# A change to a kernel

A Trainium2 kernel in raw Bass. Each change is traced through the code before it is run; then its result is given, and at the end why.

## The inputs

From the reference program:

~~~python
D_MODEL = 2048
BATCH = 1
SEQ = 256
DEPTH = 2
N_EVEN = (DEPTH + 1) // 2
N_ODD = DEPTH // 2
D_FF = 4 * D_MODEL
HEAD_DIM = 128
ROT_DIM = HEAD_DIM // 4
ROPE_THETA = 500000.0
D_RNN = D_MODEL // 2
RNN_BLOCKS = 16
RNN_BLOCK_W = D_RNN // RNN_BLOCKS
CONV_W = 4
RG_C = 8.0
H_DIL = (D_MODEL - D_RNN) // HEAD_DIM
D_DIL = H_DIL * HEAD_DIM
DIL_PATTERNS = ((128, 1), (512, 4), (2048, 16))
H_DIFF = D_MODEL // (2 * HEAD_DIM)
D_DIFF = H_DIFF * 2 * HEAD_DIM
EVEN_IN = 2 * D_RNN + 3 * D_DIL
ODD_IN = 3 * D_DIFF
BLK = 128
ALPHA = (2 * DEPTH) ** 0.25
BETA = (8 * DEPTH) ** -0.25
LN_EPS = 1e-5
RMS_EPS = 1e-5
NEG = -1e30
kernel_name = 'hybrid_rglru_dilated_diffattn_trunk'
_drawn_inputs = setup_inputs
def setup_inputs(seed: int = 0) -> dict:
    key = jax.random.key(seed)
    ks = jax.random.split(key, 24)
    f32 = jnp.float32
    def nrm(k, shape, scale):
        return jax.random.normal(k, shape, f32) * scale
    u = jax.random.uniform(ks[9], (N_EVEN, D_RNN), f32, 0.9, 0.999)
    sg = u ** (1.0 / RG_C)
    rg_lambda = jnp.log(sg) - jnp.log1p(-sg)
    return {
        'x': nrm(ks[0], (BATCH, SEQ, D_MODEL), 1.0),
        'positions': jnp.broadcast_to(jnp.arange(SEQ, dtype=jnp.int32), (BATCH, SEQ)),
        'ev_w_in': nrm(ks[1], (N_EVEN, D_MODEL, EVEN_IN), D_MODEL ** -0.5),
        'ev_conv_w': nrm(ks[2], (N_EVEN, CONV_W, D_RNN), CONV_W ** -0.5),
        'ev_conv_b': nrm(ks[3], (N_EVEN, D_RNN), 0.01),
        'ev_gate_a_w': nrm(ks[4], (N_EVEN, RNN_BLOCKS, RNN_BLOCK_W, RNN_BLOCK_W), RNN_BLOCK_W ** -0.5),
        'ev_gate_a_b': nrm(ks[5], (N_EVEN, D_RNN), 0.01),
        'ev_gate_x_w': nrm(ks[6], (N_EVEN, RNN_BLOCKS, RNN_BLOCK_W, RNN_BLOCK_W), RNN_BLOCK_W ** -0.5),
        'ev_gate_x_b': nrm(ks[7], (N_EVEN, D_RNN), 0.01),
        'ev_rg_lambda': rg_lambda,
        'ev_w_out': nrm(ks[8], (N_EVEN, D_RNN + D_DIL, D_MODEL), (D_RNN + D_DIL) ** -0.5 * BETA),
        'od_w_in': nrm(ks[10], (N_ODD, D_MODEL, ODD_IN), D_MODEL ** -0.5),
        'od_lambda_q1': nrm(ks[11], (N_ODD, HEAD_DIM), 0.1),
        'od_lambda_k1': nrm(ks[12], (N_ODD, HEAD_DIM), 0.1),
        'od_lambda_q2': nrm(ks[13], (N_ODD, HEAD_DIM), 0.1),
        'od_lambda_k2': nrm(ks[14], (N_ODD, HEAD_DIM), 0.1),
        'od_subln_g': 1.0 + nrm(ks[15], (N_ODD, 2 * HEAD_DIM), 0.02),
        'od_w_out': nrm(ks[16], (N_ODD, D_DIFF, D_MODEL), D_DIFF ** -0.5 * BETA),
        'ln_mix_g': 1.0 + nrm(ks[17], (DEPTH, D_MODEL), 0.02),
        'ln_mix_b': nrm(ks[18], (DEPTH, D_MODEL), 0.01),
        'ln_mlp_g': 1.0 + nrm(ks[19], (DEPTH, D_MODEL), 0.02),
        'ln_mlp_b': nrm(ks[20], (DEPTH, D_MODEL), 0.01),
        'mlp_w1': nrm(ks[21], (DEPTH, D_MODEL, D_FF), D_MODEL ** -0.5),
        'mlp_w2': nrm(ks[22], (DEPTH, D_FF, D_MODEL), D_FF ** -0.5 * BETA),
    }
def setup_inputs(seed=0):
    import zlib
    import numpy as np
    out = dict(_drawn_inputs(seed))
    spreads = {}
    factors = {'ev_conv_b': 8.0,
     'ev_gate_a_b': 64.0,
     'ev_gate_x_b': 64.0,
     'od_lambda_q1': 3.934,
     'od_lambda_q2': 64.0,
     'od_lambda_k2': 64.0,
     'od_subln_g': 27.005,
     'ln_mix_b': 3.41,
     'ln_mlp_b': 3.488}
    for name, (base, spread) in spreads.items():
        noise = np.random.default_rng([zlib.crc32(name.encode()), seed]).standard_normal(out[name].shape)
        drawn = base * np.exp(spread * noise) if base else spread * noise
        out[name] = __import__('jax').numpy.asarray(drawn.astype(out[name].dtype))
    for name, factor in factors.items():
        out[name] = (out[name] * factor).astype(out[name].dtype)
    return out
~~~

## The kernel

This version passes the check below. Parts that the changes do not touch are left out, as marked.

~~~python
from contextlib import ExitStack
import numpy as np
import concourse.bass as bass
from concourse import mybir
F32 = mybir.dt.float32
F32R = mybir.dt.float32r
I32 = mybir.dt.int32
ALU = mybir.AluOpType
ACT = mybir.ActivationFunctionType
AX = mybir.AxisListType
P = 128
S = 256
TOK = S // P
D = 2048
KT = D // P
# ... lines 16 to 18 left out
HD = 128
ROT = HD // 4
ROPE_THETA = 500000.0
H_DIL = 8
# ... lines 23 to 29 left out
CK = 2
CN = 512
BLK = 8
PAIRS = BLK // 2
NRAW = 8
NSPL = 4
EVEN_IN_COLS = (4, 6, 8, 5, 7, 9, 2, 0, 3, 1)
B_EIN = 0
B_EOUT = B_EIN + len(EVEN_IN_COLS)
B_M0 = B_EOUT + D // CN
B_OIN = B_M0 + 2 * (D_FF // CN)
B_OOUT = B_OIN + 3 * (D // CN)
B_M1 = B_OOUT + D // CN
# ... lines 43 to 48 stand in the diff
NQ = P // QUAD
N_EOUT = 0
N_M0 = 3
N_OOUT = N_M0 + 4 * FB - 1
N_M1 = N_OOUT + 3
# ... lines 54 to 60 stand in the diff
EVEN_PAIRS = ((4, 5), (0, 1), (2, 3), (6, 7))
ODD_PAIRS = ((0, 1), (2, 3), (4, 5), (6, 7))
# ... lines 63 to 67 left out
LN_PIECES = ((0, 256), (256, 1024), (1024, D))
K_ID, K_EVEN, K_ODD, K_INV, K_SGN, K_EPS, K_W = 0, 128, 512, 896, 897, 898, 899
# ... lines 70 to 86 left out
    def step(self, instruction):
        instruction.then_inc(self.sem, 1)
        self.n += 1
    def settle(self, engine):
        engine.wait_ge(self.sem, self.n + self.loop)
def build(nc, x, positions, ev_w_in, ev_conv_w, ev_conv_b, ev_gate_a_w, ev_gate_a_b, ev_gate_x_w,
# ... lines 93 to 99 left out
    w_m1, w_m2 = [tiles(mlp_w1[i]) for i in range(2)], [tiles(mlp_w2[i]) for i in range(2)]
    with ExitStack() as ctx:
# ... lines 102 to 105 left out
        ps = ctx.enter_context(nc.psum_tensor("ps", [P, 8, 512], F32))
        xT = sb("xT", [P, KT, 2, S], F32R)
        yT = sb("yT", [P, KT, 2, S], F32R)
        res = sb("res", [P, TOK, D])
        raw = sb("raw", [P, NRAW, CK, CN])
        w_hi = sb("w_hi", [P, NSPL, CK, CN], F32R)
        w_lo = sb("w_lo", [P, NSPL, CK, CN], F32R)
# ... lines 113 to 115 left out
        ks = sb("ks", [P, 4, S])
        vs = sb("vs", [P, TOK, CN])
        sm = sb("sm", [P, 2, 3 * P])
        late = sb("late", [P, 2048])
# ... lines 120 to 125 left out
        stats = sb("stats", [P, TOK, 4, 6])
        mv = sb("mv", [P, TOK, 2])
        tiny = sb("tiny", [P, 64])
        sp_k = sb("sp_k", [P, 4, FT_RNN])
        ident = cst[:, K_ID:K_ID + P]
        gain_bias = rg[:, 0:4].rearrange("p a b s -> p (a b s)").rearrange("p (g n) -> p g n", g=2)
        x_rnn, x_conv, gate_r, gate_i, rnn_t, gate_a = (rg[:, n] for n in range(6))
        gates_w = late[:].rearrange("p (g f d) -> p g f d", g=2, f=FT_RNN)
        probs = late[:, 0:6 * P].rearrange("p (h n) -> p h n", h=2)
# ... lines 135 to 140 stand in the diff
        hidden = qs[:].rearrange("p a s -> p (a s)").rearrange("p (n f i) -> p f n i", f=4, i=QUAD)
        ln_par, rnn_par = rg[:, 0, 0, 0:P], rg[0:64, 0, 1, 0:P]
        pos, ang, turns = (rg[0:ROT, 1, n] for n in range(3))
        lam_vec = rg[:, 2]
        std, rstd, shift = (tiny[:, 2 * n:2 * n + 2] for n in range(3))
        eps = cst[:, K_EPS:K_EPS + 1]
# ... lines 147 to 152 left out
        s_raw = [sem(f"raw_pair_{n}_loaded") for n in range(PAIRS)]
        s_hi, s_lo, s_used = sem("w_hi_made"), sem("w_lo_made"), sem("chunk_multiplied")
        s_half = sem("first_half_of_turned_block")
        s_cross, s_turned, s_roped = sem("cross_copied"), sem("turned_half_read"), sem("rotated")
        s_tok0, s_added = sem("last_chunk_token_tile_0"), sem("natural_added")
# ... lines 158 to 167 left out
        s_nact, s_ndve = sem("normalised_by_scalar"), sem("normalised_by_vector")
        s_tr, s_lnx, s_xhi, s_xlo = (sem("x_tiles_turned"), sem("ln_applied"), sem("x_hi_made"),
                                     sem("x_lo_made"))
        s_scaled, s_gained = sem("input_scaled"), sem("residual_gained")
        s_bn, s_k8, s_var, s_std, s_shift = (
            sem("block_statistics"), sem("softplus_made"), sem("variance"),
            sem("std"), sem("shift"))
# ... lines 175 to 188 left out
        s_dve, s_pool = sem("vector_step"), sem("gpsimd_step")
# ... lines 190 to 195 stand in the diff
        def ln_cols(n, kt):
            at = 64 * (n % 2) + 16 * (n // 2) + kt
# ... lines 198 to 205 stand in the diff
            for k in range(BLK):
                cols = slice(k * CK * P, (k + 1) * CK * P)
                sp.dma_start(res[:, :, cols], xv[:, :, cols]).then_inc(s_x[k], 16)
                first = w_ein[k // 2, EVEN_IN_COLS[0]][:, k % 2 * CK:k % 2 * CK + CK]
                sp.dma_start(raw[:, k], first).then_inc(s_first[k], 16)
            sp.dma_start(cst[:, P:K_W], consts[:, P:K_W]).then_inc(s_cst, 16)
# ... lines 212 to 217 left out
            def mlp(layer, b0):
                def up(blk, b):
                    for q in range(PAIRS):
                        load(blk, q, w_m1[layer][q, b])
                def move_hidden(b):
                    sp.wait_ge(s_block_tr, b + (layer * FB + 1))
# ... lines 224 to 227 left out
                def down(blk, b):
                    for q in range(PAIRS):
# ... lines 230 to 236 stand in the diff
                down(b0 + 2 * FB - 1, FB - 1)
            load_out(EVEN_OUT, B_EOUT, w_eout)
# ... lines 239 to 254 left out
        def _(pool):
# ... lines 256 to 277 left out
                    pool.dma_start(gain_bias[:, i], row.partition_broadcast(P)[:, 0, :]).then_inc(s_gb, 16)
# ... lines 279 to 285 stand in the diff
        @block.scalar
        def _(act):
            def split_hi(blk, k):
                if isinstance(blk, int) and blk * BLK + k < BLK:
                    act.wait_ge(s_first[k], 16)
                else:
                    act.wait_ge(s_raw[k % NRAW // 2], (blk + k // BLK) * 16)
# ... lines 293 to 298 stand in the diff
                    act.wait_ge(s_roped, roped)
                elif not isinstance(t, int) or t > 0:
                    act.wait_ge(s_turned, t * 2)
                nc.scalar.activation(cross[:, 0:2], ps[:, 0:2, S:2 * S], ACT.Copy).then_inc(s_cross, 1)
                act.wait_ge(s_used, (blk + 1) * BLK)
                nc.scalar.activation(cross[:, 2:4], ps[:, 2:4, S:2 * S], ACT.Copy).then_inc(s_cross, 1)
# ... lines 305 to 327 stand in the diff
                    split_hi(B_EIN, j)
# ... lines 329 to 333 left out
            def lead(n, blk):
                x_hi(n, 0)
                for j in range(1, 3):
                    split_hi(blk, j + 1)
                    x_hi(n, j)
                for j in range(3, 8):
# ... lines 340 to 351 stand in the diff
                if n == 3:
                    act.wait_ge(s_gb, 128)
# ... lines 354 to 366 stand in the diff
                    normalise(0, LN_PIECES[2:])
            def exps(idx, views):
                act.wait_ge(s_neg, idx + 1)
                for view, a, b in views:
                    ins = nc.scalar.activation(view, view, ACT.Exp, bias=neg_max[:, a, b:b + 1],
# ... lines 372 to 428 left out
            def even_events(c):
# ... lines 430 to 443 left out
                for g in range(2):
# ... lines 445 to 457 left out
                    if r == 18:
# ... lines 459 to 469 stand in the diff
                    if dst is hT:
                        act.wait_ge(s_used, last_down(b))
                    nc.scalar.activation(dst[:, :, 0].rearrange("p f (n i) -> p f n i", i=QUAD), hidden,
                                         ACT.Copy).then_inc(s_hhi, 1)
# ... lines 474 to 480 stand in the diff
                        split_hi(blk, k)
# ... lines 482 to 510 left out
            def odd_events(k, idx, kt):
                if k == 4:
                    odd_exps(idx)
                if k == 7:
                    odd_exps(idx + 1)
                if k == 10:
                    copy_pT(idx, 6)
                if k == 12:
                    squares(idx, 7)
                if k == 13:
                    copy_pT(idx + 1, 6)
                if k == 15:
                    odd_yhi(idx, 7, kt)
                if k == 16:
                    squares(idx + 1, 6)
                if k == 19:
                    odd_yhi(idx + 1, 6, kt + 2)
# ... lines 528 to 534 left out
            with act.Fori(0, GROUPS - 1) as g:
                blk = g * 3 + (B_OIN + 3)
                for k in range(2, 26):
                    split_hi(blk, k)
                    odd_events(k, g * 2 + 8, g * 4)
                    if k == 9:
                        copy_cross(blk, g * 2 + (T_OIN + 2), roped=g * 2 + 6)
# ... lines 542 to 551 stand in the diff
            def turned_chunk(blk, k, t):
                pe.wait_ge(s_lo, blk * BLK + (k + 1))
                def high(f, i):
                    both = xT[:, CK * k + i].rearrange("p h s -> p (h s)")
# ... lines 556 to 571 left out
            def natural_chunk(blk, k, pair, src, kt, start, stop):
                pe.wait_ge(s_lo, blk * BLK + (k + 1))
                for tok in range(TOK):
                    toks, bank = slice(tok * P, tok * P + P), ps[:, pair[tok]]
                    for i in range(CK):
                        hi, lo = w_hi[:, k % NSPL, i], w_lo[:, k % NSPL, i]
                        nc.tensor.matmul(bank, src[:, kt + i, 0, toks], hi, start=(start and i == 0), stop=False)
                        nc.tensor.matmul(bank, src[:, kt + i, 0, toks], lo, start=False, stop=False)
                        ins = nc.tensor.matmul(bank, src[:, kt + i, 1, toks], hi, start=False,
                                               stop=(stop and i == CK - 1))
                ins.then_inc(s_used, 1)
            def natural_end(blk, src, steps):
                for tok in range(TOK):
                    toks = slice(tok * P, tok * P + P)
                    for k, (bank, kt, start, stop) in enumerate(steps, BLK - len(steps)):
                        if tok == 0:
                            pe.wait_ge(s_lo, blk * BLK + (k + 1))
                        for i in range(CK):
                            hi, lo = w_hi[:, k % NSPL, i], w_lo[:, k % NSPL, i]
                            out = ps[:, bank + tok]
                            nc.tensor.matmul(out, src[:, kt + i, 0, toks], hi, start=(start and i == 0), stop=False)
                            nc.tensor.matmul(out, src[:, kt + i, 0, toks], lo, start=False, stop=False)
                            ins = nc.tensor.matmul(out, src[:, kt + i, 1, toks], hi, start=False,
                                                   stop=(stop and i == CK - 1))
                        if tok == 1:
                            ins.then_inc(s_used, 1)
# ... lines 598 to 617 stand in the diff
            def first_chunk():
                pe.wait_ge(s_xlo, 1)
                pe.wait_ge(s_hi, 1)
                for i in range(CK):
                    both = xT[:, i].rearrange("p h s -> p (h s)")
                    for f in range(4):
                        nc.tensor.matmul(ps[:, f], w_hi[:, 0, i, f * P:f * P + P], both, start=i == 0, stop=False)
                pe.wait_ge(s_lo, 1)
                for i in range(CK):
                    for f in range(4):
# ... lines 628 to 634 stand in the diff
                    turn_x(0, 0)
                    keep_busy(5)
                    turn_x(0, 1)
# ... lines 638 to 653 stand in the diff
            def scores(idx, q, k, bank):
                nc.tensor.matmul(ps[:, bank, 0:P], qs[:, q, 0:P], ks[:, k, 0:P], start=True, stop=True)
                return nc.tensor.matmul(ps[:, bank, P:3 * P], qs[:, q, P:S], ks[:, k], start=True, stop=True)
            def turn_probs(src, bank):
                for b in range(3):
                    ins = nc.tensor.transpose(ps[:, bank, b * P:b * P + P], src[:, b * P:b * P + P], ident)
# ... lines 660 to 692 left out
            def even_events(c):
                for s0, h0 in SLOTS:
                    s, r = divmod(c - s0, 3)
                    if 0 <= s <= 4:
                        if r == 0 and s > 0:
                            even_turn(h0 + s - 1)
                        if r == 0 and s < 4:
                            even_scores(h0 + s)
                        if r == 2 and s > 0:
                            even_pv(h0 + s - 1)
                for g in range(2):
                    if c - RG_AT[g] in (2, 5):
                        gate_products(g, (c - RG_AT[g]) // 5)
# ... lines 706 to 721 left out
            for n, (nb, kp, first, last) in enumerate(EVEN_OUT):
                if n == 0:
                    pe.wait_ge(s_v, 2)
                    pe.wait_ge(s_ylo, H_DIL)
# ... lines 726 to 729 left out
                if kp == 2 and nb == 0:
# ... lines 731 to 741 stand in the diff
                    for k in range(BLK):
                        natural_chunk(blk, k, (0, 1), xT, CK * k, k == 0, k == BLK - 1)
                def down(blk, b, src=hT, whole=4):
                    pe.wait_ge(s_hlo, b + (h0 + 1))
                    for k in range(2 * whole):
                        nb, half = divmod(k, 2)
                        if half == 0:
                            pe.wait_ge(s_added, b * 4 + (n0 + nb - 1))
                        if k == 6 and src is hT:
                            pe.wait_ge(s_block_tr, b + (h0 + 2))
                        natural_chunk(blk, k, ((4, 5), (6, 7))[nb % 2], src, CK * half, half == 0, half == 1)
                    if whole < 4:
# ... lines 754 to 760 stand in the diff
                down(b0 + 2 * FB - 1, FB - 1, hT_last, whole=3 if n == 0 else 2)
            mlp(0, B_M0, N_M0)
# ... lines 763 to 789 left out
            def odd_events(k, idx, g):
                if k == 0:
                    odd_scores(idx, 0, g)
                if k == 3:
                    odd_scores(idx + 1, 1, g)
                if k == 7:
                    odd_turn(idx, 0)
                if k == 9:
                    odd_pv(idx, 0, g, 7)
                if k == 10:
                    odd_turn(idx + 1, 1)
                if k == 12:
                    turn_head(idx, 7)
                if k == 13:
                    odd_pv(idx + 1, 1, g, 6)
                if k == 16:
                    turn_head(idx + 1, 6)
# ... lines 807 to 823 left out
            for n, (nb, kp, first, last) in enumerate(ODD_OUT):
                if n == 0:
                    pe.wait_ge(s_turned, 2 * T_OOUT)
                    pe.wait_ge(s_ylo, H_DIL + 2 * last_group)
                if first and nb == 2:
# ... lines 829 to 847 stand in the diff
                    nc.vector.tensor_tensor(dst[:, 2 * h:2 * h + 2], ps[:, 2 * h:2 * h + 2, 0:S],
                                            cross[:, 2 * h:2 * h + 2], ALU.add).then_inc(s_turned, 1)
# ... lines 850 to 858 left out
            def rotated(dst):
                own.settle(dve)
# ... lines 861 to 867 stand in the diff
                for j in range(2):
                    x_lo(0, j)
# ... lines 870 to 875 left out
            def lead(n, blk):
                for j in range(3):
                    split_lo(blk, j + 1)
                    x_lo(n, j)
                for j in range(3, 8):
# ... lines 881 to 886 stand in the diff
                nc.vector.tensor_scalar(cols, cols, ALPHA, None, ALU.mult).then_inc(s_scaled, 1)
            def gain_residual(n, nb):
# ... lines 889 to 895 stand in the diff
                nc.vector.scalar_tensor_tensor(out=cols, in0=bias, scalar=ALPHA, in1=cols, op0=ALU.mult,
                                               op1=ALU.add).then_inc(s_gained, 1)
            def add_natural(n, nb, pair, until):
                dve.wait_ge(s_used, until)
                nc.vector.tensor_tensor(res[:, :, nb * CN:nb * CN + CN], ps[:, pair[0]:pair[0] + 2],
                                        res[:, :, nb * CN:nb * CN + CN], ALU.add).then_inc(s_added, 1)
# ... lines 902 to 905 left out
            def add_end(tok, nb, n_bn):
                cols = res[:, tok, nb * CN:nb * CN + CN]
                own.step(nc.vector.tensor_tensor(cols, ps[:, (4, 6)[nb % 2] + tok], cols, ALU.add))
                own.settle(dve)
                nc.vector.bn_stats(stats[:, tok, nb], cols).then_inc(s_bn, 1)
                dve.wait_ge(s_bn, n_bn)
            def moments(n, tok):
                nc.vector.bn_aggr(mv[:, tok], stats[:, tok].rearrange("p a b -> p (a b)")).then_inc(s_var, 1)
                dve.wait_ge(s_std, 2 * n + tok + 1)
                own.step(nc.vector.reciprocal(rstd[:, tok:tok + 1], std[:, tok:tok + 1]))
                own.settle(dve)
# ... lines 917 to 922 stand in the diff
                moments(n, 0)
                minus_mean(0)
                dve.wait_ge(s_used, until)
# ... lines 926 to 933 stand in the diff
                    return tok, res[:, tok, a:b], gain_ps[:, a:b], bias_ps[:, a:b]
                return tok, res[:, tok, a:b], ps[:, 4, a - 2 * CN:b - 2 * CN], ps[:, 6, a - 2 * CN:b - 2 * CN]
            def final_gain(n):
                tok, cols, gain, _ = final_columns(n)
# ... lines 938 to 1167 left out
            def out_events(n, order, pairs, n0, base):
# ... lines 1169 to 1173 left out
                for m, (nb, kp, _, last) in enumerate(order):
                    if last and nb < 3 and n == m + 4:
# ... lines 1176 to 1187 stand in the diff
                    dve.wait_ge(s_used, blk * BLK + BLK)
                    nc.vector.transpose(tiles_turned.rearrange("p c t f i -> p (t f) c i"),
# ... lines 1190 to 1195 left out
                def hidden_lo(b, dst=hT):
                    dve.wait_ge(s_hhi, b + (h0 + 1))
                    hi, lo = (dst[:, :, h].rearrange("p f (n i) -> p f n i", i=QUAD) for h in range(2))
# ... lines 1199 to 1205 stand in the diff
                    for k in range(2, 18):
# ... lines 1207 to 1279 left out
            def odd_events(k, idx, kt):
                if k == 3:
                    odd_softmax(idx)
                if k == 5:
                    odd_probs(idx, 0)
                if k == 6:
                    odd_softmax(idx + 1)
                if k == 8:
                    odd_probs(idx + 1, 1)
                if k == 12:
                    head_norm(idx, 7)
                if k == 15:
                    odd_ylo(idx, 7, kt)
                if k == 16:
                    head_norm(idx + 1, 6)
                if k == 19:
                    odd_ylo(idx + 1, 6, kt + 2)
# ... lines 1297 to 1312 left out
            with dve.Fori(0, GROUPS - 1) as g:
                own.loop = g * OWN_GROUP
                for k in range(2, 26):
                    split_lo(g * 3 + (B_OIN + 3), k)
                    odd_events(k, g * 2 + H_DIL, g * 4)
# ... lines 1318 to 1328 stand in the diff
          "od_lambda_k2", "od_subln_g", "od_w_out", "ln_mix_g", "ln_mix_b", "ln_mlp_g", "ln_mlp_b", "mlp_w1",
          "mlp_w2"]
# ... lines 1331 to 1342 left out
~~~

## The check

Each version is built for the chip and then run in the instruction-level simulator with its race detector on. The run must end, and the outputs must be finite and agree with the reference within bounds. A version can fail by a data race, a semaphore race, a deadlock, NaN or inf, wrong values, a read of memory that it has not written, or a refusal by the build. The simulator fills memory that was never written with NaN and refuses most reads of bytes that still belong to an earlier tile.

## Change 1, to the kernel above

~~~diff
--- before.py
+++ after.py
@@ -43,6 +43,11 @@
 B_END = B_M1 + 2 * (D_FF // CN)
 FB = D_FF // CN
 GROUPS = D // CN
+X_AT = (0, 8, 20, 28)
+HALF_BANKS, FULL_BANKS = (4, 5, 0, 1, 6, 7, 4, 5), (0, 1, 6, 7)
+N_NDVE = (0, 6, 9)
+LEAD_POS = (7, 9, 11, 12)
+END_POS = (5, 6, 8, 10)
 T_OIN = 8
 T_OOUT = T_OIN + 2 * GROUPS
 QUAD = 32
@@ -54,7 +59,7 @@
 def out_order(early, late):
     o = [(nb, kp, kp == early[0], False) for nb in range(3) for kp in early]
     o += [(nb, kp, False, kp == late[-1]) for nb in range(3) for kp in late]
-    every = list(early) + list(late)
+    every = sorted(range(KT // CK), key=lambda kp: (kp < 4, kp))
     return o + [(3, kp, kp == every[0], kp == every[-1]) for kp in every]
 EVEN_OUT = out_order((4, 5, 6, 7, 0, 1), (2, 3))
 ODD_OUT = out_order((0, 1, 2, 3, 4, 5), (6, 7))
@@ -135,6 +140,8 @@
         head_o = late[:, 6 * P:6 * P + TOK * S].rearrange("p (t n) -> p t n", t=TOK)
         ln_x = ks[:].rearrange("p a s -> p (a s)").rearrange("p (b n) -> p b n", b=2)
         gain_ps, bias_ps = (ps[:, 2 * n:2 * n + 2].rearrange("p b n -> p (b n)") for n in range(2))
+        ln_half = ks[:].rearrange("p a s -> p (a s)").rearrange("p (b n) -> p b n", b=4)
+        spare = [both[:, 8 + 4 * k:12 + 4 * k] for both in (xT, yT) for k in range(2)]
         hT, hT_last = yT[:, 0:4], yT[:, 4:8]
         tiles_turned = cross[:].rearrange("p a s -> p (a s)").rearrange("p (c t f i) -> p c t f i", c=NQ, t=TOK, i=QUAD)
         tiles_moved = ks[:].rearrange("p a s -> p (a s)").rearrange("p (t a f i) -> p t a f i", t=TOK, a=NQ, i=QUAD)
@@ -190,6 +197,8 @@
         block = ctx.enter_context(nc.Block())
         def flat(ap):
             return ap.rearrange("p a b -> p (a b)")
+        def spare_part(k, part):
+            return spare[k][:, 2 * part:2 * part + 2].rearrange("p a h s -> p (a h s)")
         def ln_rows(n):
             g, b = ((ln_mix_g, ln_mix_b), (ln_mlp_g, ln_mlp_b))[n % 2]
             return g[n // 2:n // 2 + 1, :], b[n // 2:n // 2 + 1, :]
@@ -198,8 +207,8 @@
             return lnT[:, at:at + 1], lnT[:, at + 32:at + 33]
         @block.sync
         def _(sp):
-            def load(blk, q, src):
-                sp.wait_ge(s_lo, (blk - 1) * BLK + (2 * q + 2))
+            def load(blk, q, src, until=None):
+                sp.wait_ge(s_lo, (blk - 1) * BLK + (until or 2 * q + 2))
                 sp.dma_start(raw[:, 2 * q:2 * q + 2].rearrange("p k t c -> p (k t) c"), src).then_inc(s_raw[q], 16)
             xv = x[0].rearrange("(t p) n -> p t n", p=P)
             sp.dma_start(cst[:, 0:P], consts[:, 0:P]).then_inc(s_id, 16)
@@ -230,7 +239,8 @@
                         load(blk, q, w_m2[layer][b, q])
                         if q == 0:
                             move_hidden(b)
-                up(b0, 0)
+                for q in range(PAIRS):
+                    load(b0, q, w_m1[layer][q, 0], until=END_POS[3] if q == PAIRS - 1 else None)
                 with sp.Fori(0, FB - 1) as i:
                     up(i * 2 + (b0 + 1), i + 1)
                     down(i * 2 + (b0 + 2), i)
@@ -279,7 +289,7 @@
             pool.wait_ge(s_gb, 128)
             for n, (tok, a, b) in enumerate(FIN_POOL):
                 cols = res[:, tok, a:b]
-                pool.wait_ge(s_nact, 10 + n)
+                pool.wait_ge(s_nact, 4 + n)
                 nc.gpsimd.tensor_tensor(cols, cols, gain_bias[:, 0, a:b], ALU.mult).then_inc(s_pool, 1)
                 pool.wait_ge(s_pool, 1 + n)
                 nc.gpsimd.tensor_tensor(cols, cols, gain_bias[:, 1, a:b], ALU.add).then_inc(s_fin_pool, 1)
@@ -293,6 +303,22 @@
                 if not isinstance(blk, int) or blk * BLK + k >= NSPL:
                     act.wait_ge(s_used, blk * BLK + (k + 1 - NSPL))
                 nc.scalar.activation(flat(w_hi[:, k % NSPL]), flat(raw[:, k % NRAW]), ACT.Copy).then_inc(s_hi, 1)
+            def lead_hi(blk, k, x_free):
+                act.wait_ge(s_raw[k // 2], blk * 16)
+                if k < NSPL:
+                    act.wait_ge(s_used, x_free if k < 2 else (blk - 1) * BLK + 4)
+                    hi = spare_part(k, 0)
+                else:
+                    act.wait_ge(s_used, (blk - 1) * BLK + k + 1)
+                    hi = flat(w_hi[:, k % NSPL])
+                nc.scalar.activation(hi, flat(raw[:, k]), ACT.Copy).then_inc(s_hi, 1)
+            def last_block_hi(last, x_free):
+                lead_hi(last + 1, 0, x_free)
+                split_hi(last, 6)
+                lead_hi(last + 1, 1, x_free)
+                split_hi(last, 7)
+                lead_hi(last + 1, 2, x_free)
+                lead_hi(last + 1, 3, x_free)
             def copy_cross(blk, t, roped=None):
                 act.wait_ge(s_half, t + 1)
                 if roped is not None:
@@ -305,23 +331,42 @@
             def copy_v(blk, n):
                 act.wait_ge(s_used, (blk + 1) * BLK)
                 nc.scalar.activation(vs[:], ps[:, 4:6], ACT.Copy).then_inc(s_v, 1)
-            def x_hi(n, j):
-                bank = 4 + j % 4
-                act.wait_ge(s_tr, 8 * n + j + 1)
+            def x_hi(n, j, until=0):
+                m = X_AT[n] + (j if n % 2 == 0 else 4 + j)
+                bank = 4 + j % 4 if n % 2 == 0 else FULL_BANKS[j - 4]
+                act.wait_ge(s_tr, m + 1)
                 if n == 0:
                     nc.scalar.activation(xT[:, 2 * j:2 * j + 2, 0], ps[:, bank].rearrange("p (a s) -> p a s", a=2),
                                          ACT.Copy).then_inc(s_xhi, 1)
                     return
-                if j >= 2:
-                    act.wait_ge(s_xlo, 8 * n + j - 1)
+                if j >= 6 or (j >= 2 and n % 2 == 0):
+                    act.wait_ge(s_xlo, m - 1)
+                elif n % 2 == 1:
+                    act.wait_ge(s_xlo, X_AT[n] + 2 * j - 2)
+                if until:
+                    act.wait_ge(s_used, until)
                 for i in range(2):
                     g, b = ln_cols(n - 1, 2 * j + i)
                     ins = nc.scalar.activation(ln_x[:, j % 2, i * S:(i + 1) * S], ps[:, bank, i * S:(i + 1) * S],
                                                ACT.Identity, scale=g, bias=b)
                 ins.then_inc(s_lnx, 1)
-                act.wait_ge(s_lnx, 8 * (n - 1) + j + 1)
+                act.wait_ge(s_lnx, m - 7)
                 nc.scalar.activation(xT[:, 2 * j:2 * j + 2, 0], ln_x[:, j % 2].rearrange("p (a s) -> p a s", a=2),
                                      ACT.Copy).then_inc(s_xhi, 1)
+            def half_hi(n, m):
+                tok, j = divmod(m, 4)
+                bank = HALF_BANKS[m]
+                act.wait_ge(s_tr, X_AT[n] + m + 1)
+                if m >= 4:
+                    act.wait_ge(s_xlo, X_AT[n] + m - 3)
+                for i in range(2):
+                    g, b = ln_cols(n - 1, 2 * j + i)
+                    ins = nc.scalar.activation(ln_half[:, m % 4, i * P:i * P + P], ps[:, bank, i * P:i * P + P],
+                                               ACT.Identity, scale=g, bias=b)
+                ins.then_inc(s_lnx, 1)
+                act.wait_ge(s_lnx, X_AT[n] + m - 7)
+                nc.scalar.activation(xT[:, 2 * j:2 * j + 2, 0, tok * P:tok * P + P],
+                                     ln_half[:, m % 4].rearrange("p (a s) -> p a s", a=2), ACT.Copy).then_inc(s_xhi, 1)
             def first_lead():
                 for j in range(2):
                     x_hi(0, j)
@@ -340,12 +385,31 @@
                     split_hi(blk, j + 1)
                     x_hi(n, j)
                 split_hi(blk, 9)
+            def root(n, tok):
+                act.wait_ge(s_var, 2 * n + tok + 1)
+                nc.scalar.activation(std[:, tok:tok + 1], mv[:, tok, 1:2], ACT.Sqrt, bias=eps).then_inc(s_std, 1)
+            def norm_and_lead(n, blk):
+                root(n, 0)
+                lead_hi(blk, 4, 0)
+                for m in range(4):
+                    half_hi(n + 1, m)
+                root(n, 1)
+                lead_hi(blk, 5, 0)
+                half_hi(n + 1, 4)
+                half_hi(n + 1, 5)
+                lead_hi(blk, 6, 0)
+                half_hi(n + 1, 6)
+                half_hi(n + 1, 7)
+                x_hi(n + 1, 4, until=blk * BLK + 1)
+                lead_hi(blk, 7, 0)
+                x_hi(n + 1, 5, until=blk * BLK + 1)
+                x_hi(n + 1, 6, until=blk * BLK + 2)
+                split_hi(blk, 8)
+                x_hi(n + 1, 7, until=blk * BLK + 2)
+                split_hi(blk, 9)
             def layer_norm(n):
-                def root(tok):
-                    act.wait_ge(s_var, 2 * n + tok + 1)
-                    nc.scalar.activation(std[:, tok:tok + 1], mv[:, tok, 1:2], ACT.Sqrt, bias=eps).then_inc(s_std, 1)
                 def normalise(tok, pieces):
-                    act.wait_ge(s_shift, n + tok + 1)
+                    act.wait_ge(s_shift, n // 2 + tok + 1)
                     for a, b in pieces:
                         nc.scalar.activation(res[:, tok, a:b], res[:, tok, a:b], ACT.Identity,
                                              scale=rstd[:, tok:tok + 1], bias=shift[:, tok:tok + 1]).then_inc(s_nact, 1)
@@ -354,13 +418,13 @@
                     act.wait_ge(s_block_tr, 2 * FB)
                     nc.scalar.activation(gain_ps, gain_bias[:, 0, 0:2 * CN], ACT.Copy).then_inc(s_gb_ps, 1)
                     nc.scalar.activation(bias_ps, gain_bias[:, 1, 0:2 * CN], ACT.Copy).then_inc(s_gb_ps, 1)
-                root(0)
+                root(n, 0)
                 normalise(0, [p[1:] for p in FIN_POOL if p[0] == 0] if n == 3 else LN_PIECES[:2])
                 if n == 3:
                     act.wait_ge(s_bn, 30)
                     nc.scalar.activation(ps[:, 4], gain_bias[:, 0, 2 * CN:3 * CN], ACT.Copy).then_inc(s_gb_ps, 1)
                     nc.scalar.activation(ps[:, 6], gain_bias[:, 1, 2 * CN:3 * CN], ACT.Copy).then_inc(s_gb_ps, 1)
-                root(1)
+                root(n, 1)
                 if n == 3:
                     normalise(1, [p[1:] for p in FIN_POOL if p[0] == 1])
                 else:
@@ -459,11 +523,11 @@
                         gated_hi(g)
             first_lead()
             even_events(9)
-            for c in range(10, B_M0 * BLK + 2):
+            for c in range(10, B_M0 * BLK - 2):
                 split_hi(0, c)
                 even_start(c)
                 even_events(c)
-            layer_norm(0)
+            last_block_hi(B_M0 - 1, B_EOUT * BLK)
             def mlp(n, b0):
                 def hidden_hi(b, dst=hT):
                     act.wait_ge(s_sq, b + 1)
@@ -474,7 +538,7 @@
                 h0 = FB * (n // 2)
                 def last_down(b):
                     return ((b - h0) * 2 + b0 + 1) * BLK
-                lead(n + 1, b0)
+                norm_and_lead(n, b0)
                 def up_down(i, last=False):
                     blk = i * 2 + (b0 + 1)
                     for k in range(2, 18):
@@ -542,10 +606,10 @@
                     if k == 17:
                         copy_cross(blk + 1, g * 2 + (T_OIN + 3), roped=g * 2 + 7)
                 copy_v(blk + 2, g + 3)
-            for k in range(2, 34):
+            for k in range(2, 30):
                 split_hi(B_OOUT, k)
                 odd_events(k, 14, 12)
-            layer_norm(2)
+            last_block_hi(B_M1 - 1, B_OOUT * BLK)
             mlp(2, B_M1)
         @block.tensor
         def _(pe):
@@ -598,20 +662,97 @@
                         elif stop:
                             ins.then_inc(s_tok0, 1)
             def turn_x(n, j):
+                piece = 1 if j < 1 else 2 if j < 4 else 3
                 if n == 0:
                     pe.wait_ge(s_x[j], 16)
+                elif n == 2:
+                    pe.wait_ge(s_nact, piece)
+                    pe.wait_ge(s_ndve, N_NDVE[n - 1] + piece)
                 else:
-                    piece = 3 * (n - 1) + (1 if j < 1 else 2 if j < 4 else 3)
-                    pe.wait_ge(s_nact, piece)
-                    pe.wait_ge(s_ndve, piece)
-                if j >= 4:
-                    pe.wait_ge(s_xlo, 8 * n + j - 3)
+                    pe.wait_ge(s_ndve, N_NDVE[n - 1] + 3 + piece)
+                if n % 2 == 1:
+                    pe.wait_ge(s_xlo, X_AT[n] + j - 1)
+                elif j >= 4:
+                    pe.wait_ge(s_xlo, X_AT[n] + j - 3)
+                bank = 4 + j % 4 if n % 2 == 0 else FULL_BANKS[j - 4]
                 for i in range(2):
                     for tok in range(TOK):
                         at = (2 * j + i) * P
-                        ins = nc.tensor.transpose(ps[:, 4 + j % 4, i * S + tok * P:i * S + tok * P + P],
+                        ins = nc.tensor.transpose(ps[:, bank, i * S + tok * P:i * S + tok * P + P],
                                                   res[:, tok, at:at + P], ident)
                 ins.then_inc(s_tr, 1)
+            def turn_half(n, m):
+                tok, j = divmod(m, 4)
+                pe.wait_ge(s_ndve, N_NDVE[n - 1] + 3 * tok + (1 if j < 1 else 2))
+                if m >= 6:
+                    pe.wait_ge(s_xlo, X_AT[n] + m - 5)
+                for i in range(2):
+                    at = (2 * j + i) * P
+                    ins = nc.tensor.transpose(ps[:, HALF_BANKS[m], i * P:i * P + P], res[:, tok, at:at + P], ident)
+                ins.then_inc(s_tr, 1)
+            def three_products(out, act, hi, lo, start, stop):
+                nc.tensor.matmul(out, act[0], hi, start=start, stop=False)
+                nc.tensor.matmul(out, act[0], lo, start=False, stop=False)
+                return nc.tensor.matmul(out, act[1], hi, start=False, stop=stop)
+            def end_and_lead(n, last, steps):
+                blk = last + 1
+                def end_products(tok, k, i):
+                    kt, start, stop = steps[k - 4]
+                    act = [yT[:, kt + i, h, tok * P:tok * P + P] for h in range(2)]
+                    return three_products(ps[:, 6 + tok], act, w_hi[:, k % NSPL, i], w_lo[:, k % NSPL, i],
+                                          start and i == 0, stop and i == CK - 1)
+                def lead_products(tok, k, i):
+                    if i == 0 and tok == 0:
+                        pe.wait_ge(s_lo, last * BLK + LEAD_POS[k])
+                    if i == 0:
+                        pe.wait_ge(s_xlo, X_AT[n] + 4 * tok + k + 1)
+                    act = [xT[:, CK * k + i, h, tok * P:tok * P + P] for h in range(2)]
+                    hi, lo = (spare[k][:, 2 * part + i].rearrange("p h s -> p (h s)") for part in range(2))
+                    ins = three_products(ps[:, 2 + tok], act, hi, lo, k == 0 and i == 0, False)
+                    if tok == 1 and i == CK - 1:
+                        ins.then_inc(s_used, 1)
+                for k in range(4, BLK):
+                    pe.wait_ge(s_lo, last * BLK + END_POS[k - 4])
+                    for i in range(CK):
+                        ins = end_products(0, k, i)
+                ins.then_inc(s_tok0, 1)
+                pe.wait_ge(s_added, (N_EOUT, N_OOUT)[n // 2] + 3)
+                for k in range(4, BLK):
+                    end_products(1, k, 0)
+                    if k == 6:
+                        turn_half(n, 0)
+                    end_products(1, k, 1).then_inc(s_used, 1)
+                    if k == 6:
+                        turn_half(n, 1)
+                turn_half(n, 2)
+                lead_products(0, 0, 0)
+                lead_products(0, 0, 1)
+                turn_half(n, 3)
+                lead_products(0, 1, 0)
+                lead_products(0, 1, 1)
+                lead_products(0, 2, 0)
+                turn_half(n, 4)
+                lead_products(0, 2, 1)
+                turn_half(n, 5)
+                lead_products(0, 3, 0)
+                lead_products(0, 3, 1)
+                lead_products(1, 0, 0)
+                lead_products(1, 0, 1)
+                turn_half(n, 6)
+                lead_products(1, 1, 0)
+                lead_products(1, 1, 1)
+                turn_half(n, 7)
+                lead_products(1, 2, 0)
+                lead_products(1, 2, 1)
+                turn_x(n, 4)
+                lead_products(1, 3, 0)
+                lead_products(1, 3, 1)
+                turn_x(n, 5)
+                for k in range(4, BLK):
+                    pe.wait_ge(s_xlo, X_AT[n] + k + 5)
+                    natural_chunk(blk, k, (2, 3), xT, CK * k, False, k == BLK - 1)
+                    if k < 6:
+                        turn_x(n, k + 2)
             def keep_busy(count):
                 for _ in range(count):
                     nc.tensor.matmul(ps[:, 0, 0:P], ident, ident, start=True, stop=True)
@@ -628,7 +769,7 @@
                         ins = nc.tensor.matmul(ps[:, f, S:2 * S], w_lo[:, 0, i, f * P:f * P + P], xT[:, i, 0],
                                                start=False, stop=False)
                 ins.then_inc(s_used, 1)
-            def lead(n, blk, t=None):
+            def lead(n, blk, t):
                 if n == 0:
                     ahead = 2
                     keep_busy(3)
@@ -638,16 +779,13 @@
                     first_chunk()
                 else:
                     ahead = 4
-                    pe.wait_ge(s_added, (N_EOUT, N_M0 + 4 * (FB - 1), N_OOUT)[n - 1] + 2)
+                    pe.wait_ge(s_added, N_M0 + 4 * (FB - 1) + 2)
                     keep_busy(9)
                     for j in range(ahead):
                         turn_x(n, j)
                 for k in range(BLK):
                     if n > 0 or k > 0:
-                        pe.wait_ge(s_xlo, 8 * n + k + 1)
-                    if n % 2 == 1:
-                        natural_chunk(blk, k, (2, 3), xT, CK * k, k == 0, k == BLK - 1)
-                    elif n > 0 or k > 0:
+                        pe.wait_ge(s_xlo, X_AT[n] + k + 1)
                         turned_chunk(blk, k, t)
                     if k + ahead < 8:
                         turn_x(n, k + ahead)
@@ -731,11 +869,10 @@
                     pe.wait_ge(s_yalo, 2)
                 if first and nb == 3:
                     pe.wait_ge(s_sig, 4)
-                if n < len(EVEN_OUT) - 2:
+                if n < len(EVEN_OUT) - 4:
                     natural_chunk(B_EOUT, n, EVEN_PAIRS[nb], yT, CK * kp, first, last)
-                elif last:
-                    natural_end(B_EOUT + 3, yT, [(6, CK * o[1], False, o[3]) for o in EVEN_OUT[-2:]])
-                even_events(B_EOUT * BLK + n)
+                    even_events(B_EOUT * BLK + n)
+            end_and_lead(1, B_M0 - 1, [(CK * o[1], False, o[3]) for o in EVEN_OUT[-4:]])
             def mlp(n, b0, n0):
                 h0 = FB * (n // 2)
                 def up(blk):
@@ -754,7 +891,6 @@
                         pe.wait_ge(s_added, b * 4 + (n0 + whole - 1))
                         natural_end(blk, src, [((4, 6)[nb % 2], CK * half, half == 0, half == 1)
                                                for nb in range(whole, 4) for half in range(2)])
-                lead(n + 1, b0)
                 with pe.Fori(0, FB - 1) as i:
                     up(i * 2 + (b0 + 1))
                     down(i * 2 + (b0 + 2), i)
@@ -829,19 +965,29 @@
                     pe.wait_ge(s_v, 2 + GROUPS)
                 if kp == 6 and nb == 0:
                     pe.wait_ge(s_ylo, H_DIL + H_DIFF)
-                if n < len(ODD_OUT) - 2:
+                if n < len(ODD_OUT) - 4:
                     natural_chunk(B_OOUT, n, ODD_PAIRS[nb], yT, CK * kp, first, last)
-                elif last:
-                    natural_end(B_OOUT + 3, yT, [(6, CK * o[1], False, o[3]) for o in ODD_OUT[-2:]])
-                odd_events(n, H_DIL + 2 * last_group, last_group)
+                    odd_events(n, H_DIL + 2 * last_group, last_group)
+            end_and_lead(3, B_M1 - 1, [(CK * o[1], False, o[3]) for o in ODD_OUT[-4:]])
             mlp(2, B_M1, N_M1)
         @block.vector
         def _(dve):
             own = Tally(s_dve)
-            def split_lo(blk, k):
-                dve.wait_ge(s_hi, blk * BLK + (k + 1))
+            def split_lo(blk, k, pos=None):
+                dve.wait_ge(s_hi, blk * BLK + (pos or k + 1))
                 nc.vector.tensor_tensor(flat(w_lo[:, k % NSPL]), flat(raw[:, k % NRAW]),
                                         flat(w_hi[:, k % NSPL]).bitcast(F32), ALU.subtract).then_inc(s_lo, 1)
+            def spare_lo(last, k):
+                dve.wait_ge(s_hi, last * BLK + LEAD_POS[k])
+                nc.vector.tensor_tensor(spare_part(k, 1), flat(raw[:, k]), spare_part(k, 0).bitcast(F32),
+                                        ALU.subtract).then_inc(s_lo, 1)
+            def last_block_lo(last):
+                spare_lo(last, 0)
+                split_lo(last, 6, END_POS[2])
+                spare_lo(last, 1)
+                split_lo(last, 7, END_POS[3])
+                spare_lo(last, 2)
+                spare_lo(last, 3)
             def add_cross(t, dst):
                 for h in range(2):
                     dve.wait_ge(s_cross, t * 2 + (h + 1))
@@ -861,7 +1007,7 @@
                 nc.vector.tensor_tensor(dst[0:ROT], dst[0:ROT], cross[0:ROT], ALU.add).then_inc(s_roped, 1)
             def x_lo(n, j):
                 hi = xT[:, 2 * j:2 * j + 2, 0].bitcast(F32)
-                dve.wait_ge(s_xhi, 8 * n + j + 1)
+                dve.wait_ge(s_xhi, X_AT[n] + (j if n % 2 == 0 else 4 + j) + 1)
                 src = (ps[:, 4 + j % 4] if n == 0 else ln_x[:, j % 2]).rearrange("p (a s) -> p a s", a=2)
                 nc.vector.tensor_tensor(xT[:, 2 * j:2 * j + 2, 1], src, hi, ALU.subtract).then_inc(s_xlo, 1)
             def first_lead():
@@ -881,6 +1027,12 @@
                     split_lo(blk, j + 1)
                     x_lo(n, j)
                 split_lo(blk, 9)
+            def half_lo(n, m):
+                tok, j = divmod(m, 4)
+                hi, lo = (xT[:, 2 * j:2 * j + 2, h, tok * P:tok * P + P] for h in range(2))
+                dve.wait_ge(s_xhi, X_AT[n] + m + 1)
+                nc.vector.tensor_tensor(lo, ln_half[:, m % 4].rearrange("p (a s) -> p a s", a=2), hi.bitcast(F32),
+                                        ALU.subtract).then_inc(s_xlo, 1)
             def scale_input(half):
                 cols = res[:, half]
                 dve.wait_ge(s_tr, 8)
@@ -889,7 +1041,7 @@
                 cols = res[:, :, nb * CN:nb * CN + CN]
                 gain, bias = (gain_bias[:, i:i + 1, nb * CN:nb * CN + CN].to_broadcast([P, TOK, CN]) for i in range(2))
                 dve.wait_ge(s_gb, 32 * (n + 1))
-                dve.wait_ge(s_tr, 8 * (n + 1) + 2 * nb + 2)
+                dve.wait_ge(s_tr, X_AT[n + 1] + (2 * nb + 2 if n == 1 else (6, 8, 10, 12)[nb]))
                 own.step(nc.vector.scalar_tensor_tensor(out=cols, in0=cols, scalar=ALPHA, in1=gain, op0=ALU.mult,
                                                         op1=ALU.mult))
                 own.settle(dve)
@@ -917,6 +1069,46 @@
             def minus_mean(tok):
                 nc.vector.tensor_scalar(shift[:, tok:tok + 1], rstd[:, tok:tok + 1], mv[:, tok, 0:1], -1.0,
                                         ALU.mult, ALU.mult).then_inc(s_shift, 1)
+            def norm_piece(tok, a, b):
+                nc.vector.tensor_scalar(res[:, tok, a:b], res[:, tok, a:b], mv[:, tok, 0:1], rstd[:, tok:tok + 1],
+                                        ALU.subtract, ALU.mult).then_inc(s_ndve, 1)
+            def norm_and_lead(n, blk):
+                dve.wait_ge(s_tok0, n + 1)
+                add_end(0, 3, 8 * n + 7)
+                moments(n, 0)
+                for a, b in LN_PIECES:
+                    norm_piece(0, a, b)
+                half_lo(n + 1, 0)
+                dve.wait_ge(s_used, blk * BLK)
+                cols = res[:, 1, 3 * CN:4 * CN]
+                own.step(nc.vector.tensor_tensor(cols, ps[:, 7], cols, ALU.add))
+                half_lo(n + 1, 1)
+                own.settle(dve)
+                nc.vector.bn_stats(stats[:, 1, 3], cols).then_inc(s_bn, 1)
+                half_lo(n + 1, 2)
+                dve.wait_ge(s_bn, 8 * n + 8)
+                nc.vector.bn_aggr(mv[:, 1], stats[:, 1].rearrange("p a b -> p (a b)")).then_inc(s_var, 1)
+                half_lo(n + 1, 3)
+                dve.wait_ge(s_std, 2 * n + 2)
+                own.step(nc.vector.reciprocal(rstd[:, 1:2], std[:, 1:2]))
+                own.settle(dve)
+                norm_piece(1, *LN_PIECES[0])
+                norm_piece(1, *LN_PIECES[1])
+                split_lo(blk, 4)
+                half_lo(n + 1, 4)
+                norm_piece(1, *LN_PIECES[2])
+                half_lo(n + 1, 5)
+                split_lo(blk, 5)
+                half_lo(n + 1, 6)
+                half_lo(n + 1, 7)
+                split_lo(blk, 6)
+                x_lo(n + 1, 4)
+                split_lo(blk, 7)
+                x_lo(n + 1, 5)
+                x_lo(n + 1, 6)
+                split_lo(blk, 8)
+                x_lo(n + 1, 7)
+                split_lo(blk, 9)
             def layer_norm(n, until):
                 dve.wait_ge(s_tok0, n + 1)
                 add_end(0, 3, 8 * n + 7)
@@ -926,8 +1118,7 @@
                 add_end(1, 3, 8 * n + 8)
                 moments(n, 1)
                 for a, b in LN_PIECES:
-                    nc.vector.tensor_scalar(res[:, 1, a:b], res[:, 1, a:b], mv[:, 1, 0:1], rstd[:, 1:2],
-                                            ALU.subtract, ALU.mult).then_inc(s_ndve, 1)
+                    norm_piece(1, a, b)
             def final_columns(n):
                 tok, a, b = FIN_DVE[n]
                 if b <= 2 * CN:
@@ -1176,12 +1367,12 @@
                         add_natural(n0 + nb, nb, pairs[nb], base + m + 1)
                         bn(nb, n0 + nb + 1)
             even_events(9)
-            for c in range(10, B_M0 * BLK + 1):
+            for c in range(10, B_M0 * BLK - 2):
                 split_lo(0, c)
                 even_start(c)
                 even_events(c)
                 out_events(c - B_EOUT * BLK, EVEN_OUT, EVEN_PAIRS, N_EOUT, B_EOUT * BLK)
-            layer_norm(0, B_M0 * BLK)
+            last_block_lo(B_M0 - 1)
             def mlp(n, b0, n0):
                 h0 = FB * (n // 2)
                 def blocks_turned(blk, bank):
@@ -1199,7 +1390,7 @@
                     nc.vector.tensor_tensor(lo, hidden, hi.bitcast(F32), ALU.subtract).then_inc(s_hlo, 1)
                 def add_down(blk, b, nb):
                     add_natural(b * 4 + (n0 + nb), nb, ((4, 5), (6, 7))[nb % 2], blk * BLK + (2 * nb + 2))
-                lead(n + 1, b0)
+                norm_and_lead(n, b0)
                 blocks_turned(b0, 2)
                 def up_down(i, last=False, first=False):
                     blk = i * 2 + (b0 + 1)
@@ -1318,11 +1509,11 @@
                     odd_blocks(k, g * 2 + (T_OIN + 2))
             assert own.n - n_own == OWN_GROUP, own.n - n_own
             own.n, own.loop = n_own + OWN_GROUP * (GROUPS - 1), 0
-            for k in range(2, 33):
+            for k in range(2, 30):
                 split_lo(B_OOUT, k)
                 odd_events(k, 14, 12)
                 out_events(k, ODD_OUT, ODD_PAIRS, N_OOUT, B_OOUT * BLK)
-            layer_norm(2, B_M1 * BLK)
+            last_block_lo(B_M1 - 1)
             mlp(2, B_M1, N_M1)
 INPUTS = ["x", "positions", "ev_w_in", "ev_conv_w", "ev_conv_b", "ev_gate_a_w", "ev_gate_a_b", "ev_gate_x_w",
           "ev_gate_x_b", "ev_rg_lambda", "ev_w_out", "od_w_in", "od_lambda_q1", "od_lambda_k1", "od_lambda_q2",
~~~

### Trace

1. Hunks in order.
 - Constants: X_AT=(0,8,20,28), bank lists, N_NDVE, LEAD_POS, END_POS.
 - `out_order`: the last column group runs kp 4..7, then 0..3.
 - New views: `ln_half` over `ks`; `spare` = xT[8:12], xT[12:16], yT[8:12], yT[12:16].
 - SP: `load` gains `until`; the last pair of block b0 uses END_POS[3]=10.
 - Pool: s_nact threshold 10+n becomes 4+n.
 - ACT: `lead_hi`, `last_block_hi`, `half_hi`, `norm_and_lead`; `root` is lifted out; s_shift uses n//2; loops are shortened.
 - PE: `turn_x` renumbered; `turn_half`, `end_and_lead` added; the odd-n `lead` removed.
 - DVE: `spare_lo`, `last_block_lo`, `half_lo`, `norm_piece`, `norm_and_lead`; loops shortened.

2. s_tr, s_lnx, s_xhi and s_xlo counts. n=0 gives 8 increments. n=1 gives 8 halves plus j=4..7, so 12, ending at 20. n=2 gives 8, ending at 28. n=3 gives 12. X_AT agrees. s_lnx begins at n=1, so its value is m-8 before and m-7 after piece m: `act.wait_ge(s_lnx, m - 7)` matches for n=1 (m=8 gives 1) and for n=2 (m=20 gives 13). The counts agree.

3. s_ndve: is N_NDVE consistent? `norm_and_lead(0)` gives 3+3=6, the printed `layer_norm(1)` gives 3 on token 1 (9), and `norm_and_lead(2)` starts at 9. For n=2, `N_NDVE[1] + piece` = 6+piece, and s_nact counts 1..3 from `layer_norm(1)` alone. Layer norm 3 then starts s_nact at 3, so Pool's 4+n fits the old 10+n with two norms of three removed. s_shift: norms 0 and 2 no longer call `minus_mean`, so norm 1 yields one increment, and `n // 2 + tok + 1` is 1 for n=1, tok 0, and 2 for n=3, tok 0. These close.

4. s_hi order across the block boundary, with last*8=L. Before `last_block_hi`, EVEN runs c to B_M0*8-3, which is k=5 of the last block, so s_hi=L+6. Then lead0 =L+7, split6 =L+8, lead1 =L+9, split7 =L+10, lead2 =L+11, lead3 =L+12. LEAD_POS (7,9,11,12) and END_POS (5,6,8,10) match exactly. The DVE issues s_lo in the same order, so the PE's s_lo waits match. The old `range(2,34)` for B_OOUT becomes 2..29, whose last k is 29 = block 3, k=5. Afterwards `lead_hi(blk,4)` makes s_hi L+13 = blk*8+5, and `split_lo(blk,4)` waits blk*8+5. Close.

5. s_used: EVEN_OUT has 32 chunks, `n < 28` gives 28, `end_products(1,k,1)` adds 4 at k=4..7, and the lead adds 4+4. Split k=6 in the last block waits L+3, k=7 waits L+4. Both come from chunks 2 and 3, before the end section, so neither depends on the end. `lead_hi` for k 2, 3 waits (blk-1)*8+4 = L+4.

6. Are the spare buffers free? spare[0:2] is xT tiles 8..15. x_free is B_EOUT*8 for even and B_OOUT*8 for odd, when every input-projection product reading xT is counted. spare[2:4] is yT 8..15, i.e. kp 4..7. The reordered last group reads kp 4,5,6,7 in its first four chunks (L+1..L+4), and then only kp 0..3, which read yT 0..7. So L+4 frees them. The reordering is what makes this safe. The end steps therefore use yT[0:8], with `steps` = last four, kp 0..3.

7. Does the new order read yT before it is written? Groups nb 0..2 read every kp before nb=3 starts, so the waits keyed to nb == 0 precede it. Start flag: kp=4 is `every[0]`, stop is kp=3. Steps pass start False. The PE's `even_events` for the last four chunks and the earlier `odd_events` calls at n 28..31 vanish. The PE's odd_events ends at k=16 in the printed lines; even_events depends on SLOTS and RG_AT, left out. All of yT must exist before the out projection ends, so nothing useful can fall that late. ACT's even_events likewise stops at c=B_M0*8-3.

8. Did out_events lose trips? EVEN DVE previously ran c to B_M0*8, n up to 32; now n ≤ 29. The printed handler `if last and nb < 3 and n == m + 4` fires for nb=2. Late is two chunks per nb: indices 18..23, so last is m=19, 21, 23 and n=27 at most. For ODD the same. The loop includes 29. Close.

9. `spare` overwritten by x tiles: xT 8..15 (j=4..7) is written by `x_hi(n+1,4, until=blk*8+1)`. spare[0] holds xT 8..11 = j 4,5, freed by lead chunk 0; j 6,7 wait blk*8+2, chunk 1. yT spare 2,3 has hT_last = yT[4:8] and hT = yT[0:4], not overlapping. The x_lo write follows x_hi through s_xhi. Close.

10. PSUM banks. End tiles are in 6 and 7; lead accumulates in 2 and 3. EVEN_PAIRS are nb0 (4,5), nb1 (0,1), nb2 (2,3), nb3 (6,7). `end_and_lead` waits s_added ≥ N_EOUT+3 before bank 2 or the halves' 4,5,0,1, so nb 0..2 are read out. ODD_PAIRS nb2=(4,5), nb1=(2,3): also covered. Bank 6 at m=4: token 0's sum must be read first; turn_half 4 waits s_ndve for token-1's tok=1 piece 1, after the DVE add of both banks. m=5 in bank 7 waits the same. m=6 in bank 4 waits s_xlo X_AT+1, half 0 finished; m=7, bank 5, half 1. x j=4 in bank 0 waits X_AT+3 (m=2 done), j=5 bank 1 waits +4, j=6 bank 6 +5 (m=4), j=7 bank 7 +6 (m=5). The readers are ACT, whose s_lnx precedes s_xhi and s_xlo. No collision.

11. DVE reads bank 7 after s_used ≥ blk*8, the fourth end product. Bank 6 is read after s_tok0, while the PE writes 7. Close.

12. `ln_half` slot reuse: ACT writes slot m%4 after s_xlo ≥ X_AT+m-3, i.e. half m-4's low read. ln_x slot j%2 covers two ln_half slots; j=4 waits X_AT+6, halves 0..5; j=5 waits +8. Slot 0 of ln_x is ln_half 0,1: last used by m=4,5. Slot 1: m=6,7. Correct. j=6 waits m-1 = X_AT+9, x_lo(4); j=7, X_AT+10. `ks` free of attention reads: the heads finish before the out projection. tiles_moved on ks follows `blocks_turned`, after the block's products.

13. Deadlock walk of the first interleave. PE: the end products tok 1 k=6, then turn_half 0 waits s_ndve 1. DVE: norm token 0 pieces need s_std 1 from ACT root(0), which needs only s_var. ACT had `last_block_hi` before; its s_used waits are ≤ L+4. Then `lead_hi(blk,4)` waits L+5, made at tok 1 k=4, before turn_half. ACT halves 0..3 need turns 0..3; `turn_half(3)` is preceded by leads needing s_xlo X_AT+1, +2. DVE half_lo(0) runs before waiting s_used blk*8: PE k=7 needs only turn_half 1. half_lo 1 follows; half_lo 2 needs turn 2, half_lo 3 needs turn 3 after lead(0,0), s_xlo 1. PE lead(0,1) needs s_xlo 2. Then lead(0,2,0) needs s_xlo 3: available.

14. Continuing: turn_half 4 needs token-1 piece 1. ACT root(1) needs s_var from DVE after half_lo(2); ACT reaches root after half_hi 3; DVE half_lo(3) needs s_xhi 4 first: fine. Then split_lo(blk,4) needs s_hi blk*8+5, made. ACT `lead_hi(blk,5)` waits L+6, done. half 4, 5 need turns: turn 5 sits after lead(0,2,1). `lead_hi(blk,6)` waits L+7, done. half_lo(5) then split_lo 5. PE lead(0,3) needs s_xlo 4; lead(1,0) needs X_AT+5, half 4. turn 6 needs s_xlo+1; token-1 piece 2. lead(1,1) +6, lead(1,2) +7 needs half 6, turned. x_hi 4 until chunk 0's tok 1: yes; turn_x(4) after lead(1,2), needs piece 3, `N_NDVE+3+3`. `lead_hi(blk,7)` waits L+8. chunk 4 needs X_AT+9 = x_lo 4 and s_lo blk*8+5; chunk 4 then turn 6, chunk 5 turn 7. `split_hi(8)` waits s_used blk*8+5, chunk 4, before x_hi 7: needs chunk 4 only. Closes without a cycle.

15. Raw loads: `load(b0,q)` waits s_lo L+2, +4, +6, and L+10 for pair 3. Raw 6,7 of the last block are read at positions 8 and 10. Pairs 0..2 read at 1..6. But spare_lo 2, 3 read raw 2,3 of block b0, and the next `up` load pair 1 waits blk*8+4 = L+12. Good. Pair 0 waits blk*8+2=L+10 ≥ 9. `lead_hi` waits s_raw blk*16, matching `split_hi`.

16. Residual gain: threshold X_AT+(6,8,10,12) for odd norms. Columns 0..511 cover j 0,1, turned for token 1 by m=5, count 6; nb1 8; nb2 needs j 5, count 10; nb3 12. Correct. Same-engine hazards: `norm_piece(1)` follows settle; `norm_piece(0)` follows `moments`' settle. bn_stats after settle; bn_aggr after s_bn 8n+8. The s_bn wait covers the last increment.

17. One remaining width: `norm_piece(1, *LN_PIECES[2])` covers columns 1024 on, needed by turn_x(4) at 1024. turn_half j=3 reaches column 1023, piece 2. Close.

18. Weighing. The riskiest new access is the weight halves parked in yT[8:16] beside a running output projection; the reordered last group plus `(blk - 1) * BLK + 4` closes it. Unseen lines of even_events could hold an event past chunk 28, but no printed line shows one. The forecast is a pass.

Verdict before the run: it passes the check (chance of passing: 77 in 100).

### Result

The version passed the check. It also gave the right result on a Trainium2 chip.

## Why change 1 passed

A near version failed with a data race:

~~~text
PsumBankConflict: PSUM bank conflict (core 0): Activation READ(ps) and the earlier PE WRITE(ps) both use PSUM bank 4, partitions 0-31, and nothing orders them: the earlier instruction is PE instruction #1720 and engine Activation is only synchronized with PE instructions through #1715.
Prior Instruction I-4188 :  PE Matmult out=[dt.float32@ps_set+2432:[[4096, 128], [1, 128]]] in=[dt.float32@cst_set:[[899, 128], [1, 128]], dt.float32@res_set+384:[[4096, 128], [1, 128]]] start_tensor_calc=True stop_tensor_calc=True is_transpose=True tile_size=(128, 128) tile_position=(0, 0)  update:S[x_tiles_turned]++1
[cut]
~~~

From that version to this one:

~~~diff
--- before.py
+++ after.py
@@ -45,5 +45,5 @@
 GROUPS = D // CN
 X_AT = (0, 8, 20, 28)
-HALF_BANKS = (4, 6, 5, 7)
+HALF_BANKS, FULL_BANKS = (4, 5, 0, 1, 6, 7, 4, 5), (0, 1, 6, 7)
 N_NDVE = (0, 6, 9)
 LEAD_POS = (7, 9, 11, 12)
@@ -334,5 +334,5 @@
             def x_hi(n, j, until=0):
                 m = X_AT[n] + (j if n % 2 == 0 else 4 + j)
-                bank = 4 + j % 4
+                bank = 4 + j % 4 if n % 2 == 0 else FULL_BANKS[j - 4]
                 act.wait_ge(s_tr, m + 1)
                 if n == 0:
@@ -356,5 +356,5 @@
             def half_hi(n, m):
                 tok, j = divmod(m, 4)
-                at, bank = (m % 2) * S, HALF_BANKS[m // 2]
+                bank = HALF_BANKS[m]
                 act.wait_ge(s_tr, X_AT[n] + m + 1)
                 if m >= 4:
@@ -362,5 +362,5 @@
                 for i in range(2):
                     g, b = ln_cols(n - 1, 2 * j + i)
-                    ins = nc.scalar.activation(ln_half[:, m % 4, i * P:i * P + P], ps[:, bank, at + i * P:at + i * P + P],
+                    ins = nc.scalar.activation(ln_half[:, m % 4, i * P:i * P + P], ps[:, bank, i * P:i * P + P],
                                                ACT.Identity, scale=g, bias=b)
                 ins.then_inc(s_lnx, 1)
@@ -672,21 +672,22 @@
                     pe.wait_ge(s_ndve, N_NDVE[n - 1] + 3 + piece)
                 if n % 2 == 1:
-                    pe.wait_ge(s_xlo, X_AT[n] + (2, 6, 4, 8)[j - 4])
+                    pe.wait_ge(s_xlo, X_AT[n] + j - 1)
                 elif j >= 4:
                     pe.wait_ge(s_xlo, X_AT[n] + j - 3)
+                bank = 4 + j % 4 if n % 2 == 0 else FULL_BANKS[j - 4]
                 for i in range(2):
                     for tok in range(TOK):
                         at = (2 * j + i) * P
-                        ins = nc.tensor.transpose(ps[:, 4 + j % 4, i * S + tok * P:i * S + tok * P + P],
+                        ins = nc.tensor.transpose(ps[:, bank, i * S + tok * P:i * S + tok * P + P],
                                                   res[:, tok, at:at + P], ident)
                 ins.then_inc(s_tr, 1)
             def turn_half(n, m):
                 tok, j = divmod(m, 4)
-                bank = HALF_BANKS[m // 2]
                 pe.wait_ge(s_ndve, N_NDVE[n - 1] + 3 * tok + (1 if j < 1 else 2))
+                if m >= 6:
+                    pe.wait_ge(s_xlo, X_AT[n] + m - 5)
                 for i in range(2):
-                    at = (m % 2) * S + i * P
-                    ins = nc.tensor.transpose(ps[:, bank, at:at + P], res[:, tok, (2 * j + i) * P:(2 * j + i) * P + P],
-                                              ident)
+                    at = (2 * j + i) * P
+                    ins = nc.tensor.transpose(ps[:, HALF_BANKS[m], i * P:i * P + P], res[:, tok, at:at + P], ident)
                 ins.then_inc(s_tr, 1)
             def three_products(out, act, hi, lo, start, stop):
~~~

The fragile place is the eight half-tile transposes, which PE writes while ACT drains earlier ones. The PSUM page's rule decides it: two engines may not touch one bank and 32-partition quadrant at once, even at disjoint columns. The message reports the same.

The near version used `HALF_BANKS = (4, 6, 5, 7)` indexed by `m // 2`, so halves 0 and 1 shared bank 4, at columns 0 and 256. Its PE write at `ps_set+2432` is 4·512 + 384, and `res_set+384` is token 0, column 384: the second transpose of half 1. The unordered ACT read is `half_hi` on half 0. ACT is synchronized through PE instruction #1715, and the five instructions up to #1720 fit the three products of `end_products(1, 6, 1)` and the two transposes of half 1. That read waits only for its own `s_tr` count and so does not cover the half-1 transposes.

Here `HALF_BANKS` is `(4, 5, 0, 1, 6, 7, 4, 5)`, one half at a time to a bank. Reuse is held by `pe.wait_ge(s_xlo, X_AT[n] + m - 5)`: half 6 in bank 4 waits for half 0's low part, half 7 in bank 5 for half 1's. Full turns in banks 0, 1, 6, 7 wait `X_AT[n] + j - 1`, that is 3, 4, 5, 6 past `X_AT[n]`, covering halves 2 to 5. Each low part follows ACT's read through `s_lnx` and `s_xhi`.

The trace in hindsight. The forecast was right. Step 10 decided it: it recounts the bank of every half and full turn and names the wait that frees each: `s_added` for halves 0 to 3, `s_ndve` for halves 4 and 5, `s_xlo` for halves 6 and 7 and the full turns. Its "m=5 in bank 7 waits the same" is inexact: half 5 waits for piece 2 of token 1, a later count that is also safe.

Step 12 is false where it says "the heads finish before the out projection": `odd_events(n, H_DIL + 2 * last_group, last_group)` runs inside that loop, with scores at k = 0 and 3. What protects `ks` is that `half_hi` waits `s_tr` for a transpose queued on PE after those matmuls.

Step 7 rested on left-out lines (SLOTS, RG_AT) for events past chunk 28; the pass settles that for this build. Step 13 is false where it says `turn_half(3)` is preceded by leads needing `s_xlo` X_AT+1 and +2: only `lead_products(0, 0, ...)`, which needs +1, stands before it, as the same step says later. Step 16 speaks of "odd norms", but the counts (6, 8, 10, 12) serve norms 0 and 2; it is the lead index n + 1 that is odd. Neither slip changes the verdict. The remaining recounts agree with the code.

To carry over. When transposes are split into smaller pieces that one engine writes while another drains, give each live piece its own PSUM bank, and check that each bank's next write waits for the previous piece's reader; disjoint columns of one bank do not suffice.
